# A change to a kernel

A Trainium2 kernel in Tile for eight cores. Each change is traced through the code before it is run; then its result is given, and at the end why.

## The inputs

From the reference program:

~~~python
D_MODEL = 1024
BATCH = 1
SEQ = 512
DEPTH = 2
N_A_LAYERS = DEPTH // 2
N_B_LAYERS = DEPTH - N_A_LAYERS
GDN_HEADS = 8
GDN_DK = 128
GDN_DV = 128
D_QK = GDN_HEADS * GDN_DK
D_VA = GDN_HEADS * GDN_DV
GDN_CONV_CH = 2 * D_QK + D_VA
GDN_IN = 2 * D_QK + 2 * D_VA + 2 * GDN_HEADS
CONV_WIDTH = 4
CHUNK = 64
MLA_HEADS = 8
Q_LORA = 512
KV_LORA = 256
D_NOPE = 128
D_ROPE = 64
D_V = 128
ROPE_THETA = 10000.0
Q_BLOCK = 128
N_EXPERTS = 64
TOP_K = 8
N_GROUPS = 8
TOPK_GROUPS = 4
D_EXPERT = 256
D_SHARED = 256
ROUTED_SCALE = 2.5
EXPERT_BLOCK = 128
DN_ALPHA = (2 * DEPTH) ** 0.25
DN_BETA = (8 * DEPTH) ** -0.25
EPS = 1e-6
LN_EPS = 1e-5
F32 = jnp.float32
kernel_name = 'yoco_gdn_mla_moe_deepnorm'
~~~

The reference program's inputs, by name, type and shape, before any split over the cores:

~~~text
x: bfloat16 [1, 512, 1024]
a_w_in: bfloat16 [1, 1024, 4112]
a_conv_w: bfloat16 [1, 4, 3072]
a_A_log: bfloat16 [1, 8]
a_dt_bias: bfloat16 [1, 8]
a_onorm_w: bfloat16 [1, 128]
a_w_out: bfloat16 [1, 1024, 1024]
b_w_dq: bfloat16 [1, 1024, 512]
b_qnorm_w: bfloat16 [1, 512]
b_w_uq: bfloat16 [1, 512, 1536]
b_w_o: bfloat16 [1, 1024, 1024]
kv_w_dkv: bfloat16 [1024, 320]
kv_norm_w: bfloat16 [256]
kv_w_ukv: bfloat16 [256, 2048]
ln1_g: bfloat16 [2, 1024]
ln1_b: bfloat16 [2, 1024]
ln2_g: bfloat16 [2, 1024]
ln2_b: bfloat16 [2, 1024]
moe_w_router: bfloat16 [2, 1024, 64]
moe_router_bias: bfloat16 [2, 64]
moe_w_gate: bfloat16 [2, 64, 1024, 256]
moe_w_up: bfloat16 [2, 64, 1024, 256]
moe_w_down: bfloat16 [2, 64, 256, 1024]
moe_ws_gate: bfloat16 [2, 1024, 256]
moe_ws_up: bfloat16 [2, 1024, 256]
moe_ws_down: bfloat16 [2, 256, 1024]
~~~

## The kernel

This version passes the check below. Parts that the changes do not touch are left out, as marked.

~~~python
import ml_dtypes
import numpy as np
from concourse import mybir
import concourse.bass as bass
from concourse.kernels.custom_comms.mesh import (
    tile_mesh_allgather_device,
    tile_mesh_alltoall_device,
)
AXES = ("core_a", "core_b", "hbm")
GROUPS = [list(range(8))]
DT = mybir.dt
BF, F16, F32 = DT.bfloat16, DT.float16, DT.float32
Alu = mybir.AluOpType
AF = mybir.ActivationFunctionType
AX = mybir.AxisListType
ALPHA = 4.0 ** 0.25
EPS = 1e-6
LN_EPS = 1e-5
NEG = -1e30
NBUF = 6
CAP = 128
MAXP = 4
def input_shard_spec():
    return {
        "a_A_log": (None, AXES),
        "a_dt_bias": (None, AXES),
        "b_w_uq": (None, None, AXES),
        "kv_w_ukv": (None, AXES),
        "moe_w_gate": (None, AXES, None, None),
        "moe_w_up": (None, AXES, None, None),
        "moe_w_down": (None, AXES, None, None),
    }
def _mask_pack():
    p = np.arange(128)
    j, i = p[:, None], p[None, :]
    m_eq = np.where(i >= j, 0.0, NEG)
    m_el = np.where(i > j, 0.0, NEG)
    m_ca = np.concatenate([np.zeros((128, 384)), np.where(i <= j, 0.0, NEG)], 1)
    lv = []
    for l in range(7):
        b = 1 << l
        lv.append(-((j // (2 * b) == i // (2 * b)) & ((j // b) % 2 == 0) & ((i // b) % 2 == 1)).astype(np.float32))
    sel = [np.repeat((p % 8 == n)[:, None].astype(np.float32), 128, 1) for n in range(8)]
    return np.concatenate([m_eq, m_el, m_ca] + lv + sel, 1).astype(ml_dtypes.bfloat16)
def _parity_pack():
    p, r = np.arange(128)[:, None], np.arange(8)[None, :]
    return np.where(p // 64 == r % 2, 2.5, 0.0).astype(np.float32)
def _rope_pack():
    inv = 1.0 / (10000.0 ** (np.arange(0, 64, 2, dtype=np.float32) / 64))
    ang = (np.arange(512, dtype=np.float32)[:, None] * inv[None, :]).astype(np.float32)
    cos, sin = np.cos(ang).T, np.sin(ang).T
    return np.concatenate([cos, cos, -sin, sin], 0).astype(np.float32)
def kernel(tc, ins, outs):
    nc = tc.nc
    V, S, G, T, D = nc.vector, nc.scalar, nc.gpsimd, nc.tensor, nc.sync
    pid_d = nc.sync.partition_id()
    pid_v = nc.vector.partition_id()
    pid_g = nc.gpsimd.partition_id()
    def bc(ap, shape):
        return ap.to_broadcast(shape)
    def wview(t):
        return t.rearrange("(k p) c -> p k c", p=128)
    with tc.sbuf_pool(name="main", bufs=1) as pool, tc.psum_pool(name="ps", bufs=4) as psum:
        uid = [0]
        SYNC = mybir.DependencyInfo(mybir.DependencyClass.Sync, mybir.DependencyReason.DATA)
        def load(out, in_, after=None, **kw):
            i = D.dma_start(out=out, in_=in_, **kw)
            if after is not None:
                tc.add_manual_dep(i.ins, after.ins.name, SYNC, reason="keep bulk loads off the exchanges")
            return i
        def sb(shape, dt, name):
            return pool.tile(shape, dt, name=name)
        one_tag = [False]
        def ps(shape=(128, 512), dt=F32, tag=None):
            uid[0] += 1
            tag = tag or ("ps" if one_tag[0] else ("ps", "pp", "pq", "pp")[uid[0] % 4])
            return psum.tile(list(shape), dt, name="ps%d" % uid[0], tag=tag, bufs=4 if tag == "pp" else 2)
        S.preload_act_table_set("natural_log_exp_and_others")
        x_tok = pool.tile([128, 4, 1024], BF, name="x_tok", tag="xa")
# ... lines 80 to 83 left out
        wq = pool.tile([128, 8, 4, 128], BF, name="w_in_qkvz", tag="yr")
        def load_w(n):
            D.dma_start(out=wq[:, :, n, :], in_=w_in[:, :, bass.ds(pid_d * 128 + n * 1024, 128)])
# ... lines 87 to 111 left out
        w_out = pool.tile([128, 8, 1024], BF, name="w_out", tag="wo")
        D.dma_start(out=w_out[:], in_=wview(ins["a_w_out"][0]))
        lnrow = sb([70, 128], BF, "lnrow")
        for n, nm in enumerate(["ln1_g", "ln1_b", "ln2_g", "ln2_b"]):
# ... lines 116 to 119 left out
        def load_shared(l, after=None):
            o = moe_w[l]
            o["router"] = pool.tile([128, 8, 64], BF, name="w_router%d" % l, tag="router")
            load(o["router"][:], wview(ins["moe_w_router"][l]), after)
            o["rbias"] = pool.tile([128, 64], BF, name="rbias%d" % l)
            load(o["rbias"][:], ins["moe_router_bias"][l:l + 1, :].to_broadcast([128, 64]), after)
            o["sg"] = pool.tile([128, 8, 256], BF, name="sg%d" % l, tag="sg")
            o["su"] = pool.tile([128, 8, 256], BF, name="su%d" % l, tag="su")
            o["sd"] = pool.tile([128, 2, 1024], BF, name="sd%d" % l, tag="sd")
            load(o["sg"][:], wview(ins["moe_ws_gate"][l]), after)
            load(o["su"][:], wview(ins["moe_ws_up"][l]), after)
            load(o["sd"][:], wview(ins["moe_ws_down"][l]), after)
        def load_gu(l, e, after=None):
            gu = pool.tile([128, 8, 512], BF, name="gu%d_%d" % (e, l), tag="wgu", bufs=NBUF)
            load(gu[:, :, 0:256], wview(ins["moe_w_gate"][l, e]), after)
            load(gu[:, :, 256:512], wview(ins["moe_w_up"][l, e]), after)
            moe_w[l]["gu", e] = gu
        def load_wd(l, e, after=None):
            wd = pool.tile([128, 2, 1024], BF, name="wd%d_%d" % (e, l), tag="wd", bufs=NBUF)
            load(wd[:], wview(ins["moe_w_down"][l, e]), after)
            moe_w[l]["d", e] = wd
        def load_experts(l, es, after=None):
            for e in es:
                load_gu(l, e, after)
                load_wd(l, e, after)
# ... lines 145 to 154 left out
        id_bf = sb([128, 128], BF, "id_bf")
        V.tensor_scalar(id_bf[:], dif[:], 0.0, None, op0=Alu.is_equal)
        id_h = sb([128, 128], F16, "id_h")
# ... lines 158 to 174 left out
        one_h = sb([128, 128], F16, "one_h")
# ... lines 176 to 188 left out
        xds = [nc.dram_tensor("xdram%d" % l, [640, 1024], F16) for l in range(2)]
        yds = [[nc.dram_tensor("ydram%d%s" % (l, t), [640, 1024], F16) for t in "ab"] for l in range(2)]
# ... lines 191 to 198 left out
        def zero_fill(l, after=None):
            load(xds[l][0:128, :], zer[:], after)
            for t in range(2):
                for a in range(5):
                    load(yds[l][t][a * 128:(a + 1) * 128, :], zer[:], after)
        stage = [tc.sbuf_pool(name="gdn", bufs=1)]
        cur = [stage[0].__enter__()]
        def sb(shape, dt, name):
            return cur[0].tile(shape, dt, name=name)
        def next_stage(nm):
            stage[0].__exit__(None, None, None)
            stage[0] = tc.sbuf_pool(name=nm, bufs=1)
            cur[0] = stage[0].__enter__()
# ... lines 212 to 220 left out
        hT = pool.tile([128, 8, 64], F32, name="hT_x", tag="h", bufs=2)
        V.tensor_copy(hT[:], xT[:, :, bass.ds(pid_v * 64, 64)])
        def proj_mm(n, p, ks):
            for k in ks:
                T.matmul(p[:], lhsT=wq[:, k, n, :], rhs=xT[:, k, :], start=(k == 0), stop=(k == 7))
        def conv_in(n, p):
            for w in range(4):
                V.tensor_scalar(diag[:, n, w, :], id_bf[:], cwf[:, n, w:w + 1], None, op0=Alu.mult)
            pr = cur[0].tile([128, 516], F16, name="proj%d" % n, tag="proj", bufs=2)
            G.memset(pr[:, 0:3], 0.0)
            V.tensor_copy(pr[:, 3:515], p[:])
            return pr
        def conv(n, pr, tag=None):
            p2 = ps(tag=tag)
            for w in range(4):
                T.matmul(p2[:], lhsT=diag[:, n, w, :], rhs=pr[:, w:w + 512], start=(w == 0), stop=(w == 3))
            return p2
        def act_silu(n, p2):
            o = sb([128, 512], F16, "qkv%d" % n)
            S.activation(o[:], p2[:], AF.Silu)
            return o
# ... lines 242 to 288 left out
        sqk = cur[0].tile([128, 512], BF, name="sqk", tag="sq")
# ... lines 290 to 296 left out
        CLR, CKD, CGL, CB = 0, 1, 2, 3
# ... lines 298 to 320 left out
        rn = cur[0].tile([128, 2, 512], F32, name="rn")
# ... lines 322 to 326 left out
        EL = sb([128, 512], F16, "EL")
        EQ = sb([128, 512], F16, "EQ")
        RQ = sb([128, 512], F16, "RQ")
# ... lines 330 to 338 left out
        LT = sb([128, 4, 128], F16, "LT")
        V.tensor_tensor(LT[:].rearrange("p a b -> p (a b)"), pKK[:], EL[:], op=Alu.mult)
        for c in range(4):
            cs = slice(c * 128, (c + 1) * 128)
            S.activation(EQ[:, cs], pEQ[:, cs], AF.Exp, bias=ng[:, c:c + 1])
        S.activation(RQ[:], pRQ[:], AF.Exp)
# ... lines 345 to 347 left out
        ltall = pool.tile([128, 7, 4, 128], F16, name="ltall", tag="xa")
        lts = []
        def level_mask(l, eng):
            t = ltall[:, l]
            eng.tensor_tensor(t, LT[:], bc(lvm[:, l:l + 1, :], [128, 4, 128]), op=Alu.mult)
            lts.append(t)
        level_mask(0, V)
        level_mask(1, V)
        for l in range(2, 7):
            level_mask(l, G)
        one_tag[0] = True
        halves = (slice(0, 2), slice(2, 4))
        pA = [ps([128, 2, 128], tag="pp") for _ in halves]
        pT_ = [ps([128, 2, 128], tag="pp") for _ in halves]
        A, Tm = [None, None], [None, None]
        def snap(dst, src, l, q, nm, eng):
            t = cur[0].tile([128, 2, 128], F16, name="%s_%d_%d" % (nm, l, q), tag="%s%d" % (nm, q), bufs=2)
            (S.copy if eng is S else eng.tensor_copy)(t[:], src[:])
            dst[q] = t
        for q, h_ in enumerate(halves):
            id2 = bc(id_h[:].unsqueeze(1), [128, 2, 128])
            T.matmul(pT_[q][:], lhsT=id_h[:], rhs=id2, start=True, stop=False)
            T.matmul(pA[q][:], lhsT=id_h[:], rhs=id2, start=True, stop=False)
            for i in range(2):
                T.matmul(pT_[q][:, i, :], lhsT=lts[0][:, q * 2 + i, :], rhs=id_h[:], start=False, stop=(i == 1))
            T.matmul(pA[q][:], lhsT=id_h[:], rhs=lts[0][:, h_, :], start=False, stop=True)
            snap(Tm, pT_[q], 0, q, "Tm", S)
            snap(A, pA[q], 0, q, "Am", V)
        def fill(l):
            if l == 3:
                held["vc"] = conv(2, pr2, tag="pq")
            elif l == 1:
                for c in range(4):
                    cs = slice(c * 128, (c + 1) * 128)
                    T.transpose(hold("k", [128, 4, 128], F16)[:, c, :], kn[:, cs], id_h[:])
            elif l in (2, 4):
                for c in range(l - 2, l):
                    for k in range(8):
                        T.matmul(hold("z", [128, 4, 128])[:, c, :], lhsT=xT[:, k, c * 128:(c + 1) * 128], rhs=wq[:, k, 3, :],
                                 start=(k == 0), stop=(k == 7))
                if l == 4:
                    T.matmul(hold("nq")[:], lhsT=one_bf[:], rhs=sqq[:], start=True, stop=True)
            elif l == 5:
                for c in range(4):
                    cs = slice(c * 128, (c + 1) * 128)
                    T.transpose(hold("v", [128, 4, 128], F16)[:, c, :], vT[0][:, cs], id_h[:])
        def side_work(l):
            if l == 1:
                S.preload_act_table_set("silu_and_others")
                qT.append(act_silu(0, pqc))
                V.tensor_tensor(kw[:], hold("k")[:], eb(CLR), op=Alu.mult)
            elif l == 2:
                V.tensor_tensor(kd[:], hold("k")[:], eb(CKD), op=Alu.mult)
                V.tensor_tensor(sqq[:], qT[0][:], qT[0][:], op=Alu.mult)
            elif l == 3:
                vT.append(act_silu(2, held["vc"]))
            elif l == 4:
                S.activation(zs[:], hold("z")[:], AF.Silu)
                S.preload_act_table_set("natural_log_exp_and_others")
                S.activation(rn[:, 1, :], hold("nq")[:], AF.Ln, bias=epsc[:, 0:1])
                S.activation(rn16[:, 1, :], rn[:, 1, :], AF.Exp, scale=-0.5, bias=epsc[:, 3:4])
                G.tensor_tensor(zs[:], zs[:], bc(onorm[:].unsqueeze(1), [128, 4, 128]), op=Alu.mult)
            elif l == 5:
                V.tensor_tensor(qn_[:], qT[0][:], rn16[:, 1, :], op=Alu.mult)
                G.tensor_tensor(qg[:], qn_[:], RQ[:], op=Alu.mult)
                V.tensor_tensor(vb[:], hold("v")[:], eb(CB), op=Alu.mult)
            elif l == 6:
                for c in range(4):
                    cs = slice(c * 128, (c + 1) * 128)
                    T.matmul(hold("kq")[:, cs], lhsT=kn[:, cs], rhs=qn_[:, cs], start=True, stop=True)
                V.tensor_tensor(attnT[:], hold("kq")[:], EQ[:], op=Alu.mult)
        sqq = cur[0].tile([128, 512], BF, name="sqq", tag="sq")
# ... lines 420 to 422 left out
        def hold(nm, shape=(128, 512), dt=F32):
            if nm not in held:
                held[nm] = ps(shape, dt, tag="pq")
            return held[nm]
        qn_ = sb([128, 512], F16, "qn_")
        qg = sb([128, 512], F16, "qg")
        kw = pool.tile([128, 4, 128], F16, name="kw", tag="hhi", bufs=2)
        kd = pool.tile([128, 4, 128], F16, name="kd", tag="hhi", bufs=2)
        vb = pool.tile([128, 4, 128], F16, name="vb", tag="hlo", bufs=2)
        attnT = pool.tile([128, 512], F16, name="attnT", tag="hlo", bufs=2)
        eb = lambda n: bc(ecol[:, n, :].unsqueeze(2), [128, 4, 128])
        for l in range(1, 7):
            M1 = [None, None]
            for q in range(2):
                pm = ps([128, 2, 128], tag="ps")
                for i in range(2):
                    T.matmul(pm[:, i, :], lhsT=lts[l][:, q * 2 + i, :], rhs=Tm[q][:, i, :], start=True, stop=True)
                snap(M1, pm, l, q, "M1", S if q and l not in (2, 5) else V)
            fill(l)
            for q in range(2):
# ... lines 443 to 449 left out
                if l < 6:
                    snap(Tm, pT_[q], l, q, "Tm", S if l not in (1, 5) else V)
                snap(A, pA[q], l, q, "Am", V if (q == 0 or l < 6) else S)
            side_work(l)
        one_tag[0] = False
        plr = ps([128, 70], BF)
        T.transpose(plr[:], lnrow[:], id_bf[0:70, 0:70])
        lnpq = pool.tile([128, 70], F32, name="lnpq")
        V.tensor_copy(lnpq[:], plr[:])
# ... lines 459 to 466 left out
        wT = sb([128, 4, 128], F16, "wT")
        S.copy(wT[:], pw[:])
        u = rn[:, 0, :].rearrange("p (a b) -> p a b", a=4)
        vn0 = cur[0].tile([128, 128], F16, name="vn0", tag="vn", bufs=2)
        V.tensor_copy(vn0[:], pu[:, 0, :])
        V.tensor_copy(u[:, 1:4, :], pu[:, 1:4, :])
        ogT = pool.tile([128, 512], F16, name="ogT", tag="oT")
# ... lines 474 to 478 left out
        def put_og(c):
            pT = ps([128, 128], F16)
            T.transpose(pT[:], og[:, c, :], id_h[:])
            S.copy(ogT[:, c * 128:(c + 1) * 128], pT[:])
        for c in range(4):
            cs = slice(c * 128, (c + 1) * 128)
            vn = vn0 if c == 0 else cur[0].tile([128, 128], F16, name="vn%d" % c, tag="vn", bufs=2)
            if c > 0:
# ... lines 487 to 496 left out
            if c < 3:
                S16n = cur[0].tile([128, 128], F16, name="S16_%d" % c, tag="S16_", bufs=2)
                S32n = cur[0].tile([128, 128], F32, name="S32_%d" % c, tag="S32_", bufs=2)
                if c == 0:
                    V.tensor_copy(S16n[:], pS[:])
                    V.tensor_copy(S32n[:], pS[:])
                else:
                    V.scalar_tensor_tensor(S16n[:], S32[:], ecol[:, CGL, c:c + 1], pS[:], op0=Alu.mult, op1=Alu.add)
                    V.scalar_tensor_tensor(S32n[:], S32[:], ecol[:, CGL, c:c + 1], pS[:], op0=Alu.mult, op1=Alu.add)
                S16, S32 = S16n, S32n
            S.activation(sq_j[:], po[:], AF.Square, accum_out=ssq[:, c:c + 1])
            S.activation(rstd[:, c:c + 1], ssq[:, c:c + 1], AF.Ln, scale=1.0 / 128, bias=epsc[:, 0:1])
            S.activation(rstd[:, c:c + 1], rstd[:, c:c + 1], AF.Exp, scale=-0.5)
            V.scalar_tensor_tensor(og[:, c, :], po[:], rstd[:, c:c + 1], zs[:, c, :], op0=Alu.mult, op1=Alu.mult)
            if c > 0:
                put_og(c - 1)
        put_og(3)
        def exchange_heads(oT, nm):
            rec = pool.tile([128, 8, 64], F16, name="rec_" + nm, tag="rec")
            tile_mesh_alltoall_device(tc, rec[:], oT[:].rearrange("p (s t) -> p s t", s=8), "R p S t -> S p R t",
                                      replica_groups=GROUPS)
            return rec
        def out_proj(rec, w):
            p = ps([128, 8, 64])
            got = None
            for d in range(8):
                for h in range(8):
                    i_ = T.matmul(p[:, d, :], lhsT=w[:, h, d * 128:(d + 1) * 128], rhs=rec[:, h, :],
                                  start=(h == 0), stop=(h == 7))
                    got = got or i_
            return p, got
        def layer_norm(h_prev, p, which, l, nm):
            y32 = sb([128, 8, 64], F32, "y32" + nm)
            y16 = pool.tile([128, 8, 64], F16, name="y16" + nm, tag="oT")
            ysq = sb([128, 8, 64], BF, "ysq" + nm)
            st = ps([128, 2, 64])
            for q in range(2):
                hs = slice(q * 4, q * 4 + 4)
                V.scalar_tensor_tensor(y32[:, hs, :], h_prev[:, hs, :], ALPHA, p[:, hs, :], op0=Alu.mult, op1=Alu.add)
                V.tensor_copy(y16[:, hs, :], y32[:, hs, :])
                S.activation(ysq[:, hs, :], y32[:, hs, :], AF.Square)
# ... lines 538 to 549 left out
            S.activation(rs[:], var[:], AF.Ln, bias=epsc[:, 1:2])
            S.activation(rs[:], rs[:], AF.Exp, scale=-0.5)
            h = pool.tile([128, 8, 64], F32, name="h" + nm, tag="h", bufs=2)
            hi = pool.tile([128, 8, 64], F16, name="hhi" + nm, tag="hhi", bufs=2)
            lo = pool.tile([128, 8, 64], F16, name="hlo" + nm, tag="hlo", bufs=2)
            for q in range(2):
                hs = slice(q * 4, q * 4 + 4)
                V.tensor_tensor(y32[:, hs, :], y32[:, hs, :], bc(rs[:].unsqueeze(1), [128, 4, 64]), op=Alu.mult)
                for d in range(q * 4, q * 4 + 4):
                    g_, b_ = lnp[:, 2 * which, l, d:d + 1], lnp[:, 2 * which + 1, l, d:d + 1]
                    if d % 2 == 0:
                        S.activation(h[:, d, :], y32[:, d, :], AF.Identity, scale=g_, bias=b_)
                    else:
                        V.tensor_scalar(h[:, d, :], y32[:, d, :], g_, b_, op0=Alu.mult, op1=Alu.add)
                V.tensor_copy(hi[:, hs, :], h[:, hs, :])
                V.tensor_tensor(lo[:, hs, :], h[:, hs, :], hi[:, hs, :], op=Alu.subtract)
            return h, hi, lo
        def moe(l, h, hi, lo):
            W = moe_w[l]
            nm = "m%d" % l
            got_x = []
            pxs = ps([64, 8, 128], F16)
            for d in range(8):
                T.transpose(pxs[:, d, :], hi[:, d, :], id_h[:])
            xs = sb([64, 1024], F16, "xs" + nm)
            V.tensor_copy(xs[:, 0:512], pxs[:, 0:4, :].rearrange("p a b -> p (a b)"))
            S.copy(xs[:, 512:1024], pxs[:, 4:8, :].rearrange("p a b -> p (a b)"))
            xdram, ydram = xds[l], yds[l]
            tile_mesh_allgather_device(tc, xdram[128:640, :], xs[:], "R p f -> S (R p) f", replica_groups=GROUPS)
            pl = ps([128, 64])
            for half in range(2):
                n = 0
                for src in (hi, lo):
                    for d in range(8):
                        T.matmul(pl[half * 64:half * 64 + 64, :], lhsT=src[:, d, :], rhs=W["router"][:, d, :],
                                 start=(n == 0), stop=(n == 15), tile_position=(0, half * 64))
                        n += 1
            sc = sb([128, 64], F32, "sc" + nm)
            S.activation(sc[:], pl[:], AF.Exp, scale=-1.0)
            S.preload_act_table_set("silu_and_others")
            V.tensor_scalar(sc[:], sc[:], 1.0, None, op0=Alu.add)
            V.reciprocal(sc[:], sc[:])
            bi = sb([128, 64], F32, "bi" + nm)
            V.tensor_tensor(bi[:], sc[:], W["rbias"][:], op=Alu.add)
            m8 = sb([128, 8, 8], F32, "m8" + nm)
            for g in range(8):
                V.max(m8[:, g, :], bi[:, g * 8:(g + 1) * 8])
            gs = sb([128, 8], F32, "gs" + nm)
            V.tensor_tensor(gs[:], m8[:, :, 0], m8[:, :, 1], op=Alu.add)
            gm = sb([128, 8], F32, "gm" + nm)
            V.max(gm[:], gs[:])
            gk = sb([128, 8], F32, "gk" + nm)
            V.tensor_scalar(gk[:], gs[:], gm[:, 3:4], 1.0, op0=Alu.is_ge, op1=Alu.subtract)
            mb = sb([128, 8, 8], F32, "mb" + nm)
            V.scalar_tensor_tensor(mb[:], bc(gk[:].unsqueeze(2), [128, 8, 8]), 1e30, bi[:].rearrange("p (g e) -> p g e", g=8),
                                   op0=Alu.mult, op1=Alu.add)
            t8 = sb([128, 8], F32, "t8" + nm)
            V.max(t8[:], mb[:].rearrange("p g e -> p (g e)"))
            wt = sb([128, 64], F32, "wt" + nm)
            ws = sb([128, 1], F32, "ws" + nm)
            V.scalar_tensor_tensor(wt[:], mb[:].rearrange("p g e -> p (g e)"), t8[:, 7:8], sc[:], op0=Alu.is_ge, op1=Alu.mult,
                                   accum_out=ws[:])
            V.tensor_scalar(ws[:], ws[:], 1e-20, None, op0=Alu.add)
            V.reciprocal(ws[:], ws[:])
            gate = sb([128, 64], F16, "gate" + nm)
            V.tensor_scalar(gate[:], wt[:], ws[:, 0:1], parc[:, 0:1], op0=Alu.mult, op1=Alu.mult)
            grec = sb([128, 8, 8], F16, "grec" + nm)
            tile_mesh_alltoall_device(tc, grec[:], gate[:].rearrange("p (s e) -> p s e", s=8), "R p S e -> S p R e",
                                      replica_groups=GROUPS)
            pgu = ps([128, 4, 64])
            for m in range(4):
                w = W["sg"] if m < 2 else W["su"]
                for d in range(8):
                    T.matmul(pgu[:, m, :], lhsT=w[:, d, (m % 2) * 128:(m % 2 + 1) * 128], rhs=hi[:, d, :],
                             start=(d == 0), stop=(d == 7))
            sgl = sb([128, 2, 64], F32, "sgl" + nm)
            S.activation(sgl[:], pgu[:, 0:2, :], AF.Silu)
            hs = sb([128, 2, 64], F16, "hs" + nm)
            V.tensor_tensor(hs[:], sgl[:], pgu[:, 2:4, :], op=Alu.mult)
            psh = ps([128, 8, 64])
            for d in range(8):
                for m in range(2):
                    T.matmul(psh[:, d, :], lhsT=W["sd"][:, m, d * 128:(d + 1) * 128], rhs=hs[:, m, :],
                             start=(m == 0), stop=(m == 1))
            res = sb([128, 8, 64], F32, "res" + nm)
            V.scalar_tensor_tensor(res[:], psh[:], 1.0 / ALPHA, h[:], op0=Alu.mult, op1=Alu.add)
            tg = sb([128, 4, 8, 2], F16, "tg" + nm)
            G.tensor_copy(tg[:, :, :, 0], bc(tokid[:].unsqueeze(2), [128, 4, 8]))
            g4 = grec[:].rearrange("p (c two) e -> p c two e", two=2)
            got_g = V.tensor_tensor(tg[:, :, :, 1], g4[:, :, 0, :], g4[:, :, 1, :], op=Alu.add)
            load_gu(l, 5, got_g)
            sel = sb([128, 4, 8], F16, "sel" + nm)
            V.tensor_scalar(sel[:], tg[:, :, :, 1], 0.0, None, op0=Alu.is_gt)
            ppos = ps([128, 4, 8])
            T.matmul(ppos[:], lhsT=tri_h[:], rhs=sel[:], start=True, stop=False)
            for c in range(3):
                T.matmul(ppos[:, c + 1:4, :], lhsT=one_h[:], rhs=bc(sel[:, c:c + 1, :], [128, 3 - c, 8]),
                         start=False, stop=(c == 2))
            posm = sb([128, 4, 8], F32, "posm" + nm)
            V.scalar_tensor_tensor(posm[:], ppos[:], 1.0, sel[:], op0=Alu.add, op1=Alu.mult)
            idx = sb([128, 8], DT.int32, "idx" + nm)
            wsl = sb([128, 8], F32, "wsl" + nm)
            pix = ps([128, 8, 2])
            def gather(pm, e_pm, e, px, ix, ws_, tgc, suffix):
                P = cur[0].tile([128, 4, 128], F16, name="P%s%s" % (suffix, nm), tag="P", bufs=2)
                for c in range(4):
                    V.tensor_scalar(P[:, c, :], iota1[:], pm[:, c, e_pm], None, op0=Alu.is_equal)
                for c in range(4):
                    T.matmul(px, lhsT=P[:, c, :], rhs=tgc(c), start=(c == 0), stop=(c == 3))
                V.tensor_scalar(ix, px[:, 0:1], prow[:, 0:1], None, op0=Alu.max)
                V.tensor_copy(ws_, px[:, 1:2])
                xg = cur[0].tile([128, 1024], F16, name="xg%s%s" % (suffix, nm), tag="xg", bufs=7)
                G.indirect_dma_start(out=xg[:], out_offset=None, in_=xdram[:, :],
                                     in_offset=bass.IndirectOffsetOnAxis(ap=ix, axis=0))
                return xg
            def st_in(xg, suffix):
                pxt = ps([128, 8, 128], F16)
                for d in range(8):
                    got_x.append(T.transpose(pxt[:, d, :], xg[:, d * 128:(d + 1) * 128], id_h[:]))
                xt = cur[0].tile([128, 8, 128], F16, name="xt%s%s" % (suffix, nm), tag="xt", bufs=2)
                V.tensor_copy(xt[:, 0:4, :], pxt[:, 0:4, :])
                S.copy(xt[:, 4:8, :], pxt[:, 4:8, :])
                return xt
            def st_gu(xt, gu, ws_, suffix):
                p = ps()
                for d in range(8):
                    T.matmul(p[:], lhsT=xt[:, d, :], rhs=gu[:, d, :], start=(d == 0), stop=(d == 7))
                sl = cur[0].tile([128, 256], F32, name="sl%s%s" % (suffix, nm), tag="sl", bufs=2)
                S.activation(sl[:], p[:, 0:256], AF.Silu)
                hu = cur[0].tile([128, 256], F16, name="hu%s%s" % (suffix, nm), tag="hu", bufs=2)
                V.scalar_tensor_tensor(hu[:], sl[:], ws_, p[:, 256:512], op0=Alu.mult, op1=Alu.mult)
                return hu
            def st_t(hu, suffix):
                p = ps([128, 2, 128], F16)
                for m in range(2):
                    T.transpose(p[:, m, :], hu[:, m * 128:(m + 1) * 128], id_h[:])
                ht = cur[0].tile([128, 2, 128], F16, name="ht%s%s" % (suffix, nm), tag="ht", bufs=2)
                V.tensor_copy(ht[:], p[:])
                return ht
            def st_dn(ht, wd, ix, suffix, table=1):
                Y = cur[0].tile([128, 1024], F16, name="Y%s%s" % (suffix, nm), tag="Y", bufs=4)
                for hh in range(2):
                    p = ps()
                    for m in range(2):
                        T.matmul(p[:], lhsT=ht[:, m, :], rhs=wd[:, m, hh * 512:(hh + 1) * 512],
                                 start=(m == 0), stop=(m == 1))
                    (S.copy if hh else V.tensor_copy)(Y[:, hh * 512:(hh + 1) * 512], p[:])
                G.indirect_dma_start(out=ydram[table][:, :], out_offset=bass.IndirectOffsetOnAxis(ap=ix, axis=0),
                                     in_=Y[:], in_offset=None, compute_op=Alu.add)
            Xg = [gather(posm, slice(e, e + 1), e, pix[:, e, :], idx[:, e:e + 1], wsl[:, e:e + 1],
                         lambda c, e=e: tg[:, c, e, :], "%d" % e) for e in range(8)]
            yrec = pool.tile([128, 8, 1024], F16, name="yrec" + nm, tag="xa")
            def send(table):
                tile_mesh_alltoall_device(tc, yrec[table * 64:table * 64 + 64], ydram[table][128:640, :],
                                          "R (S p) f -> S p R f", replica_groups=GROUPS)
            xt = {0: st_in(Xg[0], "0")}
            load_wd(l, 5, got_x[0])
            hu, ht = {}, {}
            for e in range(9):
                if e < 8:
                    hu[e] = st_gu(xt[e], W["gu", e], wsl[:, e:e + 1], "%d" % e)
                if e > 0:
                    ht[e - 1] = st_t(hu[e - 1], "%d" % (e - 1))
                if e + 1 < 8:
                    xt[e + 1] = st_in(Xg[e + 1], "%d" % (e + 1))
                    if e in (1, 2):
                        load_experts(l, [e + 5], got_x[-1])
                    elif e == 4 and l == 0:
                        load_latent(got_x[-1])
                    elif e == 5 and l == 0:
                        load_experts(1, range(1), got_x[-1])
                if e > 0:
                    st_dn(ht[e - 1], W["d", e - 1], idx[:, e - 1:e], "%d" % (e - 1), 0 if e - 1 in (0, 2, 4) else 1)
                if e == 7:
                    send(0)
            pcnt = ps([128, 8])
            for c in range(4):
                T.matmul(pcnt[0:1, :], lhsT=one_h[:, 0:1], rhs=sel[:, c, :], start=(c == 0), stop=(c == 3))
            npass = sb([1, 9], F32, "npass" + nm)
            V.tensor_scalar(npass[:, 0:8], pcnt[0:1, :], float(CAP), None, op0=Alu.is_gt)
            for k in range(2, MAXP):
                V.scalar_tensor_tensor(npass[:, 0:8], pcnt[0:1, :], float(CAP * k), npass[:, 0:8],
                                       op0=Alu.is_gt, op1=Alu.add)
            V.reduce_max(npass[:, 8:9], npass[:, 0:8], axis=AX.X)
            npi = sb([1, 9], DT.int32, "npi" + nm)
            V.tensor_copy(npi[:], npass[:])
            most = nc.values_load(npi[0:1, 8:9], min_val=0, max_val=MAXP - 1)
            with tc.If(most > 0):
                for e in range(8):
                    n_e = nc.values_load(npi[0:1, e:e + 1], min_val=0, max_val=MAXP - 1)
                    with tc.For_i(0, n_e, 1):
                        V.tensor_scalar(posm[:, :, e], posm[:, :, e], -float(CAP), None, op0=Alu.add)
                        sfx = "f%d" % e
                        W["gu", e] = pool.tile([128, 8, 512], BF, name="gu%s_%d" % (sfx, l), tag="yr")
                        load(W["gu", e][:, :, 0:256], wview(ins["moe_w_gate"][l, e]))
                        load(W["gu", e][:, :, 256:512], wview(ins["moe_w_up"][l, e]))
                        W["d", e] = pool.tile([128, 2, 1024], BF, name="wd%s_%d" % (sfx, l), tag="rec2")
                        load(W["d", e][:], wview(ins["moe_w_down"][l, e]))
                        pixf = ps([128, 2])
                        idxf = cur[0].tile([128, 1], DT.int32, name="idx%s%s" % (sfx, nm), tag="idxf")
                        wsf = cur[0].tile([128, 1], F32, name="wsl%s%s" % (sfx, nm), tag="wslf")
                        xg = gather(posm, slice(e, e + 1), e, pixf[:], idxf[:], wsf[:],
                                    lambda c, e=e: tg[:, c, e, :], sfx)
                        st_dn(st_t(st_gu(st_in(xg, sfx), W["gu", e], wsf[:], sfx), sfx), W["d", e], idxf[:], sfx)
            S.preload_act_table_set("natural_log_exp_and_others")
            send(1)
            pr = ps([128, 8, 64])
            first = []
            for d in range(8):
                for r in range(8):
                    first.append(T.matmul(pr[:, d, :], lhsT=yrec[:, r, d * 128:(d + 1) * 128], rhs=id2h[:],
                             start=(r == 0), stop=(r == 7)))
            return res, pr, first[0]
        lat_w = []
        def load_latent(after):
            w_dqkv = pool.tile([128, 8, 832], BF, name="w_dqkv", tag="wo")
            load(w_dqkv[:, :, 0:512], wview(ins["b_w_dq"][0]), after)
            load(w_dqkv[:, :, 512:832], wview(ins["kv_w_dkv"]), after)
            lat_w.append(w_dqkv)
        def ln_after_moe(l, h, hi, lo, nm):
            res, pr, first = moe(l, h, hi, lo)
            return layer_norm(res, pr, 1, l, nm) + (first,)
        rec0 = exchange_heads(ogT, "a")
        next_stage("moe0")
        p0, got_a = out_proj(rec0, w_out)
        zero_fill(0, got_a)
        load_wd(0, 3, got_a)
        load_experts(0, range(4, 5), got_a)
        h1, h1h, h1l = layer_norm(hT, p0, 0, 0, "a")
        h2, h2h, h2l, got_y = ln_after_moe(0, h1, h1h, h1l, "b")
        load_shared(1, got_y)
        load_experts(1, range(1, 2), got_y)
        next_stage("mla")
        man.__exit__(None, None, None)
        man = tc.manual_schedule(engines={mybir.EngineType.Activation, mybir.EngineType.PE})
        man.__enter__()
        w_dq, w_dkv = lat_w[0][:, :, 0:512], lat_w[0][:, :, 512:832]
        lat = [sb([128, 7, 64], F16, "lat%d" % i) for i in range(2)]
        pc = ps([128, 6, 64])
        pkr = ps([64, 2, 64])
        for m in range(6):
            for si, src in enumerate((h2h, h2l)):
                for d in range(8):
                    lw = w_dq[:, d, m * 128:(m + 1) * 128] if m < 4 else w_dkv[:, d, (m - 4) * 128:(m - 3) * 128]
                    T.matmul(pc[:, m, :], lhsT=lw, rhs=src[:, d, :], start=(si == 0 and d == 0), stop=(si == 1 and d == 7))
        for sw in range(2):
            for half in range(2):
                sh = half ^ sw
                for si, src in enumerate((h2h, h2l)):
                    for d in range(8):
                        T.matmul(pkr[half * 32:(half + 1) * 32, sw, :], lhsT=w_dkv[:, d, 256 + sh * 32:256 + sh * 32 + 32],
                                 rhs=src[:, d, :], start=(si == 0 and d == 0), stop=(si == 1 and d == 7),
                                 tile_position=(0, half * 32))
        rloc = sb([128, 64], F32, "rloc")
        G.tensor_copy(rloc[:], rope[:, bass.ds(pid_g * 64, 64)])
        rsin = sb([64, 64], F32, "rsin")
        G.tensor_copy(rsin[:], rloc[64:128, :])
# ... lines 807 to 819 left out
        lrs = sb([128, 2, 64], F32, "lrs")
        S.activation(lrs[:, 0, :], pst[:, 0, :], AF.Ln, scale=1.0 / 512, bias=epsc[:, 0:1])
        S.activation(lrs[:, 1, :], pst[:, 1, :], AF.Ln, scale=1.0 / 256, bias=epsc[:, 0:1])
        S.activation(lrs[:], lrs[:], AF.Exp, scale=-0.5)
        kr1 = sb([64, 2, 64], F32, "kr1")
        V.tensor_tensor(kr1[:, 0, :], pkr[:, 0, :], rloc[0:64, :], op=Alu.mult)
        V.tensor_tensor(kr1[:, 1, :], pkr[:, 1, :], rsin[:], op=Alu.mult)
        kr2 = sb([64, 64], F32, "kr2")
        G.tensor_tensor(kr2[:], kr1[:, 0, :], kr1[:, 1, :], op=Alu.add)
        krl = sb([64, 64], F16, "krl")
        G.tensor_copy(lat[0][0:64, 6, :], kr2[:])
# ... lines 831 to 835 left out
        V.tensor_tensor(lc[:, 4:6, :], lc[:, 4:6, :], bc(lrs[:, 1:2, :], [128, 2, 64]), op=Alu.mult)
        S.copy(lat[0][:, 0:6, :], lc[:])
        lall = [pool.tile([128, 8, 7, 64], F16, name="lall%d" % i, tag=("xa", "yr")[i]) for i in range(2)]
        tile_mesh_allgather_device(tc, lall[0][:], lat[0][:], "R p k t -> S p R k t", replica_groups=GROUPS)
# ... lines 840 to 860 left out
        w_o = pool.tile([128, 8, 1024], BF, name="w_o", tag="wo")
        load(w_o[:], wview(ins["b_w_o"][0]), got_lat)
        load_experts(1, range(2, 3), got_lat)
        qh = [[sb([128, 512], F16, "qh%d%d" % (a, b)) for b in range(2)] for a in range(2)]
        kh = [sb([128, 512], F16, "kh%d" % b) for b in range(2)]
        vtk = sb([128, 4, 128], F16, "vtk")
        S.copy(vtk[:], pvv[:])
        S.copy(kh[0][:], pkn[:])
        V.tensor_tensor(kh[1][:], pkn[:], kh[0][:], op=Alu.subtract)
        S.copy(qh[0][0][:], pq[:])
        V.tensor_tensor(qh[0][1][:], pq[:], qh[0][0][:], op=Alu.subtract)
        qr32 = sb([128, 512], F32, "qr32")
        V.tensor_tensor(qr32[:], pqr[:], rope[:], op=Alu.mult)
        S.copy(qh[1][0][:], qr32[:])
        V.tensor_tensor(qh[1][1][:], qr32[:], qh[1][0][:], op=Alu.subtract)
        khr = lambda part, b, nk: kh[b][:, 0:nk] if part == 0 else lall[b][:, 0:nk // 64, 6, :]
        oT = pool.tile([128, 512], F16, name="oT", tag="oT")
        SCALE = 192.0 ** -0.5
# ... lines 879 to 882 left out
        for i in blocks:
            T.matmul(sc_ps[i][:, 0:(i + 1) * 128], lhsT=id_bf[:], rhs=caus[:, (3 - i) * 128:512], start=True, stop=False)
        for part in range(2):
            for i in blocks:
                nk = (i + 1) * 128
                qs = slice(i * 128, (i + 1) * 128)
                for n, (a, b) in enumerate(((0, 0), (0, 1), (1, 0))):
                    T.matmul(sc_ps[i][:, 0:nk], lhsT=qh[part][a][:, qs], rhs=khr(part, b, nk), start=False,
                             stop=(part == 1 and n == 2))
        def soft_a(i):
            nk = (i + 1) * 128
            p = sc_ps[i]
            mx = sb([128, 2], F32, "mx%d" % i)
            V.reduce_max(mx[:, 0:1], p[:, 0:nk], axis=AX.X)
            V.tensor_scalar(mx[:, 1:2], mx[:, 0:1], -SCALE, None, op0=Alu.mult)
            pe = cur[0].tile([128, 512], F32, name="pe%d" % i, tag="pe", bufs=2)
            sm = sb([128, 2], F32, "sm%d" % i)
            S.activation(pe[:, 0:nk], p[:, 0:nk], AF.Exp, scale=SCALE, bias=mx[:, 1:2], accum_out=sm[:, 0:1])
            V.reciprocal(sm[:, 1:2], sm[:, 0:1])
            pn = cur[0].tile([128, 512], F16, name="pn%d" % i, tag="pn", bufs=2)
            V.tensor_scalar(pn[:, 0:nk], pe[:, 0:nk], sm[:, 1:2], None, op0=Alu.mult)
            pns[i] = pn
        def soft_b(i):
            pt = ps([128, 4, 128], F16)
            for c in range(i + 1):
                T.transpose(pt[:, c, :], pns[i][:, c * 128:(c + 1) * 128], id_h[:])
            pTs = cur[0].tile([128, 4, 128], F16, name="pTs%d" % i, tag="pTs", bufs=2)
            S.copy(pTs[:, 0:i + 1, :], pt[:, 0:i + 1, :])
            pns[i] = pTs
        def soft_c(i):
            po = ps([128, 128])
            for c in range(i + 1):
                T.matmul(po[:], lhsT=vtk[:, c, :], rhs=pns[i][:, c, :], start=(c == 0), stop=(c == i))
            V.tensor_copy(oT[:, i * 128:(i + 1) * 128], po[:])
# ... lines 917 to 927 left out
        soft_c(0)
        man.__exit__(None, None, None)
        man = tc.manual_schedule(engines={mybir.EngineType.Activation})
        man.__enter__()
        rec1 = exchange_heads(oT, "b")
        next_stage("moe1")
        p1, got_o = out_proj(rec1, w_o)
        load_experts(1, range(3, 5), got_o)
        h3, h3h, h3l = layer_norm(h2, p1, 0, 1, "c")
        h4, _, _, _ = ln_after_moe(1, h3, h3h, h3l, "d")
        of = pool.tile([64, 1024], BF, name="of", tag="h", bufs=2)
        for hh in range(2):
            p = ps([64, 4, 128])
            for d in range(4):
                T.transpose(p[:, d, :], h4[:, hh * 4 + d, :], idf)
            (V.tensor_copy if hh else S.copy)(of[:, hh * 512:(hh + 1) * 512], p[:].rearrange("p a b -> p (a b)"))
        oall = pool.tile([64, 8, 1024], BF, name="oall", tag="xa")
        tile_mesh_allgather_device(tc, oall[:], of[:], "R p f -> S p R f", replica_groups=GROUPS)
        for hh in range(2):
            (D if hh else S).dma_start(out=outs[0][0].rearrange("(r p) f -> p r f", p=64)[:, hh * 4:hh * 4 + 4, :],
                                       in_=oall[:, hh * 4:hh * 4 + 4, :])
        man.__exit__(None, None, None)
        stage[0].__exit__(None, None, None)
~~~

## The check

Each version is built for the chip and then run in the instruction-level simulator with its race detector on. The run must end, and the outputs must be finite and agree with the reference within bounds. A version can fail by a data race, a semaphore race, a deadlock, NaN or inf, wrong values, a read of memory that it has not written, or a refusal by the build. The simulator fills memory that was never written with NaN and refuses most reads of bytes that still belong to an earlier tile. Tile gives a tile its slot at its first write; tiles of one tag take their slots in the order in which the code first writes them, while other ready work may be reordered; a deadlock over slots is found when the kernel is built.

## Change 1, to the kernel above

~~~diff
--- before.py
+++ after.py
@@ -696,37 +696,113 @@
                     (S.copy if hh else V.tensor_copy)(Y[:, hh * 512:(hh + 1) * 512], p[:])
                 G.indirect_dma_start(out=ydram[table][:, :], out_offset=bass.IndirectOffsetOnAxis(ap=ix, axis=0),
                                      in_=Y[:], in_offset=None, compute_op=Alu.add)
-            Xg = [gather(posm, slice(e, e + 1), e, pix[:, e, :], idx[:, e:e + 1], wsl[:, e:e + 1],
-                         lambda c, e=e: tg[:, c, e, :], "%d" % e) for e in range(8)]
+            Xg = []
+            def look(e):
+                Xg.append(gather(posm, slice(e, e + 1), e, pix[:, e, :], idx[:, e:e + 1], wsl[:, e:e + 1],
+                                 lambda c, e=e: tg[:, c, e, :], "%d" % e))
+            man_moe = tc.manual_schedule(engines={mybir.EngineType.PE, mybir.EngineType.DVE})
+            man_moe.__enter__()
+            look(0)
+            pcnt = ps([128, 8])
+            for c in range(4):
+                T.matmul(pcnt[0:1, :], lhsT=one_h[:, 0:1], rhs=sel[:, c, :], start=(c == 0), stop=(c == 3))
+            ncl = sb([1, 8], DT.int32, "ncl" + nm)
+            V.tensor_scalar(ncl[:], pcnt[0:1, :], 1.0, float(CAP), op0=Alu.max, op1=Alu.min)
+            npass = sb([1, 9], F32, "npass" + nm)
+            V.tensor_scalar(npass[:, 0:8], pcnt[0:1, :], float(CAP), None, op0=Alu.is_gt)
+            for e in range(1, 5):
+                look(e)
             yrec = pool.tile([128, 8, 1024], F16, name="yrec" + nm, tag="xa")
             def send(table):
                 tile_mesh_alltoall_device(tc, yrec[table * 64:table * 64 + 64], ydram[table][128:640, :],
                                           "R (S p) f -> S p R f", replica_groups=GROUPS)
-            xt = {0: st_in(Xg[0], "0")}
+            def dyn(ap, e):
+                return ap.shape_from_register(T.shape_register(e))
+            def ex_regs(e):
+                n_e = T.value_load(ncl[0:1, e:e + 1], min_val=1, max_val=CAP)
+                T.move_shape([T.shape_register(e)], [[(1, n_e)]])
+            def ex_in(e):
+                xt = cur[0].tile([128, 8, 128], BF if l else F16, name="xt%d%s" % (e, nm), tag="xt", bufs=2)
+                for half in range(2):
+                    p = ps([128, 4, 128])
+                    for d in range(4):
+                        c0 = (half * 4 + d) * 128
+                        got_x.append(T.matmul(dyn(p[:, d, :], e), lhsT=Xg[e][:, c0:c0 + 128],
+                                              rhs=dyn(id_bf[:, 0:128], e), start=True, stop=True))
+                    (S.copy if half else V.tensor_copy)(xt[:, half * 4:half * 4 + 4, :], p[:])
+                return xt
+            def ex_gu(e):
+                p = ps()
+                if l == 0:
+                    for d in range(8):
+                        T.matmul(p[:], lhsT=xt[e][:, d, :], rhs=W["gu", e][:, d, :], start=(d == 0), stop=(d == 7))
+                else:
+                    for m in range(4):
+                        for d in range(8):
+                            T.matmul(dyn(p[:, m * 128:(m + 1) * 128], e), lhsT=W["gu", e][:, d, m * 128:(m + 1) * 128],
+                                     rhs=dyn(xt[e][:, d, :], e), start=(d == 0), stop=(d == 7))
+                sl = cur[0].tile([128, 256], F32, name="sl%d%s" % (e, nm), tag="sl", bufs=2)
+                S.activation(sl[:], p[:, 0:256], AF.Silu)
+                return p, sl
+            def ex_hu(e, p, sl):
+                t = cur[0].tile([128, 2, 128], F16, name="hu%d%s" % (e, nm), tag="hu", bufs=2)
+                V.tensor_tensor(t[:].rearrange("p m f -> p (m f)"), sl[:], p[:, 256:512], op=Alu.mult)
+                return t
+            def ex_t(e):
+                p = ps([128, 2, 128], F16)
+                for m in range(2):
+                    T.transpose(p[:, m, :], hu[e][:, m, :], id_h[:])
+                ht = cur[0].tile([128, 2, 128], F16, name="ht%d%s" % (e, nm), tag="ht", bufs=2)
+                V.tensor_copy(ht[:], p[:])
+                hu[e] = ht
+            def ex_dn(e, table):
+                Y = cur[0].tile([128, 1024], F16, name="Y%d%s" % (e, nm), tag="Y", bufs=4)
+                for hh in range(2):
+                    p = ps()
+                    for m in range(2):
+                        T.matmul(p[:], lhsT=hu[e][:, m, :], rhs=W["d", e][:, m, hh * 512:(hh + 1) * 512],
+                                 start=(m == 0), stop=(m == 1))
+                    if hh:
+                        S.activation(Y[:, 512:1024], p[:], AF.Copy, scale=wsl[:, e:e + 1])
+                    else:
+                        V.tensor_scalar(Y[:, 0:512], p[:], wsl[:, e:e + 1], None, op0=Alu.mult)
+                G.indirect_dma_start(out=ydram[table][:, :], out_offset=bass.IndirectOffsetOnAxis(ap=idx[:, e:e + 1], axis=0),
+                                     in_=Y[:], in_offset=None, compute_op=Alu.add)
+            xt, hu = {}, {}
+            ex_regs(0)
+            xt[0] = ex_in(0)
             load_wd(l, 5, got_x[0])
-            hu, ht = {}, {}
-            for e in range(9):
-                if e < 8:
-                    hu[e] = st_gu(xt[e], W["gu", e], wsl[:, e:e + 1], "%d" % e)
+            look(5)
+            for e in range(1, 8):
+                ex_regs(e)
+            for e in range(8):
+                gu_ps = ex_gu(e)
+                if e > 0 and l == 0:
+                    ex_t(e - 1)
+                if e == 0:
+                    look(6)
+                if e + 1 < 8:
+                    xt[e + 1] = ex_in(e + 1)
+                hu[e] = ex_hu(e, *gu_ps)
+                if e == 0:
+                    look(7)
+                if e in (1, 2):
+                    load_experts(l, [e + 5], got_x[-1])
+                elif e == 4 and l == 0:
+                    load_latent(got_x[-1])
+                elif e == 5 and l == 0:
+                    load_experts(1, range(1), got_x[-1])
                 if e > 0:
-                    ht[e - 1] = st_t(hu[e - 1], "%d" % (e - 1))
-                if e + 1 < 8:
-                    xt[e + 1] = st_in(Xg[e + 1], "%d" % (e + 1))
-                    if e in (1, 2):
-                        load_experts(l, [e + 5], got_x[-1])
-                    elif e == 4 and l == 0:
-                        load_latent(got_x[-1])
-                    elif e == 5 and l == 0:
-                        load_experts(1, range(1), got_x[-1])
-                if e > 0:
-                    st_dn(ht[e - 1], W["d", e - 1], idx[:, e - 1:e], "%d" % (e - 1), 0 if e - 1 in (0, 2, 4) else 1)
+                    ex_dn(e - 1, 0 if e - 1 in (0, 2, 4) else 1)
                 if e == 7:
                     send(0)
+            if l == 0:
+                ex_t(7)
+            ex_dn(7, 1)
+            man_moe.__exit__(None, None, None)
             pcnt = ps([128, 8])
             for c in range(4):
                 T.matmul(pcnt[0:1, :], lhsT=one_h[:, 0:1], rhs=sel[:, c, :], start=(c == 0), stop=(c == 3))
-            npass = sb([1, 9], F32, "npass" + nm)
-            V.tensor_scalar(npass[:, 0:8], pcnt[0:1, :], float(CAP), None, op0=Alu.is_gt)
             for k in range(2, MAXP):
                 V.scalar_tensor_tensor(npass[:, 0:8], pcnt[0:1, :], float(CAP * k), npass[:, 0:8],
                                        op0=Alu.is_gt, op1=Alu.add)
~~~

### Trace

1. The hunk, in order.
 - The eager `Xg` list becomes `look(e)`, called for 0, 1-4, 5, 6, 7 (tags "P", "xg"; tile `pix`).
 - `man_moe` fixes the order of PE and DVE.
 - `pcnt`, a new `ncl` ([1,8] int32) and `npass` move ahead of the experts.
 - `dyn` and `ex_regs` give PE a runtime column count per expert.
 - `ex_in` replaces `st_in`: two fp32 PSUM tiles [128,4,128], identity matmuls, tag "xt".
 - `ex_gu`, `ex_hu`, `ex_t`, `ex_dn` replace `st_gu`, `st_t`, `st_dn` in the main loop (tags "sl", "hu", "ht", "Y"); `wsl` moves to the output. Layer 1 computes gate/up transposed.
 - The loop is reordered; the later `npass` lines go, while the second `pcnt` stays.

2. Gather slots. "xg" has `bufs=7`. `look(0)` to `look(6)` take seven slots. `look(7)` needs the slot of `Xg[0]`, whose last readers are the `ex_in(0)` matmuls. Those precede `look(7)` in PE order, and nothing in `ex_in(0)` needs `Xg[7]`. "P" has two slots, each released by four matmuls placed directly after its DVE writes. No cycle closes here.

3. PSUM tags. Untagged `ps` rotates "ps" (2), "pp" (4), "pq" (2), "pp". Can a long-lived tile starve the ring? `pix` stays live until `look(7)` and may occupy one of two slots of a tag. The expert-0 sequence is `ex_gu(0)`, then two tiles of `ex_in(1)`, then `ex_hu(0)` releases the gate/up tile. Tiles of "ps" or "pq" recur only every fourth allocation, so neither `ex_in(1)` tile has the gate/up tile's tag unless the tag is "pp", which has four slots. For layer 0, e ≥ 1, `ex_t`, `ex_in`, `ex_in` follow the gate/up tile: distances 1 to 3, the same answer. `pcnt` is read by both of its DVE instructions at once. No slot deadlock is seen.

4. The counts. `ncl` is written by `V.tensor_scalar(ncl[:], pcnt[0:1, :], 1.0, float(CAP), op0=Alu.max, op1=Alu.min)`; `pcnt` row 0 is written for all eight columns by the four matmuls, and `sel` was formed earlier. So `n_e` = min(max(count, 1), 128). DVE reading PSUM and writing int32 in SBUF is legal by the Trainium skill's PSUM page. `T.value_load` reads after that write, as a tile dependency. `npass` columns 0-7 are written before the later `scalar_tensor_tensor`, which reads the second `pcnt`, rebuilt with the same values.

5. Operand shapes in `ex_in(0)`. `lhsT=Xg[0][:, c0:c0+128]` is 128 slots by 128 features; `rhs=dyn(id_bf[:, 0:128], e)` is 128 slots by `n_e` columns; the output is `p[:, d, 0:n_e]`, features by slots. One tile is 4 × 128 × 4 = 2048 bytes, one bank. fp16 stationary with bf16 moving is a 2-byte pair. Each d is a whole group (`start=True, stop=True`), so a later `first_mm` clearing the bank's bits loses no partial sum, because it clears bits and not data. That part holds.

6. What is read from that tile? The copy is `(S.copy if half else V.tensor_copy)(xt[:, half * 4:half * 4 + 4, :], p[:])`, the full 4 × 128 columns. Only columns 0 to `n_e`-1 of each d were written. With 512 tokens, `TOP_K` 8 and 64 experts, 4096 picks are shared among 64 experts: a mean of 64, so not every expert can reach 128. At `n_e` = 64, columns 64-127, 192-255, 320-383 and 448-511 of `p` have no writer under that tile's name. Is there another writer, such as a memset of `p` or a start over a full region? None is printed between `p = ps([128, 4, 128])` and the copy. The matmul's `first_mm` clears written-bits only; by the PSUM page, bytes of the region that are not written keep their old data.

7. What do those bytes hold? PSUM slots have been in use since the projections, so the tail holds an earlier tile's bytes, or NaN if that bank's bytes were never touched. On either reading the copy takes in data the new tile does not own. The check refuses most reads of bytes that still belong to an earlier tile. `V.tensor_copy` for half 0 of expert 0 meets this whenever `n_e` < 128 on that core; otherwise the next expert with a shorter list does, and the mean of 64 means some do.

8. Could the excess be harmless, since the empty slots have gate 0? `wsl` multiplies only in `ex_dn`, after the read. It would turn finite garbage rows into zero, but does not make the read in step 6 legal, and 0 times NaN or inf stays NaN. The removed `st_in` transposed all 128 columns, so its full copy was covered; the full-width copy was retained while the writes were narrowed.

9. Remaining places. Layer 1 `ex_gu` repeats the pattern: four m blocks write `n_e` columns each, then `S.activation(sl[:], p[:, 0:256], AF.Silu)` and `p[:, 256:512]` in `ex_hu` read everything. Layer 0 `ex_gu` writes all of `p[:]`, with only its xt input tainted. `ex_t` and `ex_dn` write full tiles before reading. In layer 1 `hu` already has features on partitions, so the omission of `ex_t` is consistent: `lhsT=hu[e][:, m, :]` contracts features. The scale moved after the down projection commutes with it. The `send(0)` call still follows `ex_dn(6, ...)`; table 0 holds experts 0, 2 and 4.

10. Registers. Eight shape registers are set, one per expert; `ex_regs(0)` precedes `ex_in(0)`, and the other seven precede the main loop. The Trainium skill does not say how many shape registers PE has or whether a matmul accepts them, so a refusal by the build stays possible but has no printed line behind it.

11. Weighing. The slots, counts, bank use and orientation hold. The certain fault is the full `p[:]` copy of a tile written only to `n_e` columns, first in `ex_in` of layer 0, met before any wrong value or NaN could reach an output. A refusal over shape registers is only an unknown. The forecast is a read of bytes the tile never wrote, which still hold an earlier tile's data.

Verdict before the run: it reads memory that it has not written, or goes out of bounds (chance of passing: 13 in 100).

### Result

The version read memory that it had not written, or went out of bounds.

~~~text
concourse.bass_interp.WorkerFailure: Worker process crashed during simulation: 1 (exit code 1), 2 (exit code 1), 3 (exit code 1), 4 (exit code 1), 5 (exit code 1), 6 (exit code 1), 7 (exit code 1), 8 (exit code 1)
Worker 1 raised RuntimeError: Attempt to read data for psum tensor ps70_1224 (id: 70) accessed memory that's potentially conflicting with
- ps46_723 (line 77, id: 46)
- ps62_909 (line 77, id: 62)
~~~

## Trying a fix

Steps 6 and 7 found it: `ps70_1224` is likely half 0 of `ex_in(0)`, its full copy meeting columns whose bytes still belong to `ps46_723` and `ps62_909`. Those columns need a writer. Step 9's layer 1 `ex_gu` has the same slip and is mended too.

~~~diff
--- before.py
+++ after.py
@@ -726,4 +726,5 @@
                 for half in range(2):
                     p = ps([128, 4, 128])
+                    V.memset(p[:], 0.0)
                     for d in range(4):
                         c0 = (half * 4 + d) * 128
@@ -738,4 +739,5 @@
                         T.matmul(p[:], lhsT=xt[e][:, d, :], rhs=W["gu", e][:, d, :], start=(d == 0), stop=(d == 7))
                 else:
+                    V.memset(p[:], 0.0)
                     for m in range(4):
                         for d in range(8):
~~~

Each `V.memset` gives all 2048 bytes per partition an owner before the narrow matmuls; their starting matmuls overwrite the first `n_e` columns of each block, and zeros remain elsewhere. The memsets join the fixed DVE order ahead of copies that already had to precede `ex_hu`, so no new slot cycle appears. What could remain is how register-shaped accesses are tracked, or the tolerance of layer 1's bf16 `xt`, both hidden until now by the first refusal. Chance of passing: 80 in 100.

The patched version passed the check.

The run confirms that giving the narrowed tiles a full write cures the reported read; not run on a chip. No run tested the `ex_gu` memset alone. The narrow matmuls stay, but now wait for a DVE write of all 512 columns. The forecast's "copies that already had to precede `ex_hu`" is false for half 1 of `ex_in(e + 1)` against `ex_hu(e)`: `S.copy` is not in DVE order, nor awaited by that `ex_hu(e)`. Placing `ps70_1224` in `ex_in(0)` rests on left-out lines.

## Why change 1 failed

The rule comes from the check, which refuses most reads of bytes that still belong to an earlier tile: a PSUM tile must be written wherever it is read, and by the Trainium skill's PSUM page `first_mm` clears bits, not data. Before the change, full-width transposes and matmuls wrote every column that was read. On a chip (not run) the tail would be stale values, kept in slots past `n_e`, whose weight is 0 and whose rows likely lie in `ydram` 0 to 127, outside the sent `128:640`; `prow` is in left-out lines. Finite stale values would then likely do no harm, and only the checker would object. An inf or NaN in layer 0 also enters the transposes of `ex_t`, whose slots are the contracted dimension; what a chip would make of it there is open. The patch puts zeros in place of the stale values either way.

The trace in hindsight. Step 6 decided it. Its figures recount: 4096 picks over 64 experts is 64, and the four listed tails are right for `n_e` = 64.

Step 8 is false in "The removed `st_in`": only its calls ahead of and in the main loop went, and the function still serves the overflow loop.

Step 10's doubt is settled: the build accepted PE shape registers, since the simulator ran.

Step 9's second place still reads all of `p` in the patched version, but after a `V.memset` has written it.

Step 7's placing at half 0 of expert 0 is likely, not named by the message.

To carry over. When a change narrows PSUM writes to a runtime count, check every later read of that tile: each must stay within the columns written, or the other columns that it reads must be written first.
